# A change to a kernel

A Trainium2 kernel in raw Bass. Each change is traced through the code before it is run; then its result is given, and at the end why.

## The inputs

From the reference program:

~~~python
D_MODEL = 1024
BATCH = 1
SEQ = 256
DEPTH = 1
MEM_LEN = 256
W_A = D_MODEL
A_CONV = 3
W_B = D_MODEL
B_CONV = 31
X_HEADS = 4
X_HEAD_DIM = D_MODEL // X_HEADS
W_X = X_HEADS * X_HEAD_DIM
N_BRANCH = 3
N_IN = 3 * W_A + 2 * W_B + W_X + N_BRANCH * D_MODEL
SPLITS = [W_A, 2 * W_A, 3 * W_A, 3 * W_A + 2 * W_B, 3 * W_A + 2 * W_B + W_X]
N_GROUPS = 4
EXPERTS_PER_GROUP = 8
N_EXPERTS = N_GROUPS * EXPERTS_PER_GROUP
TOP_K_IN_GROUP = 2
D_FF_EXPERT = D_MODEL // 2
EPS = 1e-6
kernel_name = "hybrid_gated_conv_xattn_hmoe"
_drawn_inputs = setup_inputs
def setup_inputs(seed: int = 0) -> dict:
    key = jax.random.key(seed)
    ks = jax.random.split(key, 26)
    f32 = jnp.float32
    nrm = lambda k, shape, scale: jax.random.normal(k, shape, f32) * scale
    L, D = DEPTH, D_MODEL
    return {
        "x": nrm(ks[0], (BATCH, SEQ, D), 1.0),
        "mem": nrm(ks[1], (BATCH, MEM_LEN, D), 1.0),
        "mix_norm_g": 1.0 + nrm(ks[2], (L, D), 0.02),
        "mem_norm_g": 1.0 + nrm(ks[3], (L, D), 0.02),
        "w_in": nrm(ks[4], (L, D, N_IN), D ** -0.5),
        "b_gate": nrm(ks[5], (L, N_BRANCH * D), 0.02),
        "conv_a_w": nrm(ks[6], (L, A_CONV, W_A), A_CONV ** -0.5),
        "w_out_a": nrm(ks[7], (L, W_A, D), W_A ** -0.5),
        "b_glu": nrm(ks[8], (L, 2 * W_B), 0.02),
        "conv_b_w": nrm(ks[9], (L, B_CONV, W_B), B_CONV ** -0.5),
        "conv_b_b": nrm(ks[10], (L, W_B), 0.02),
        "ln_b_g": 1.0 + nrm(ks[11], (L, W_B), 0.02),
        "ln_b_b": nrm(ks[12], (L, W_B), 0.02),
        "w_out_b": nrm(ks[13], (L, W_B, D), W_B ** -0.5),
        "b_out_b": nrm(ks[14], (L, D), 0.02),
        "w_kv": nrm(ks[15], (L, D, 2 * W_X), D ** -0.5),
        "w_out_x": nrm(ks[16], (L, W_X, D), W_X ** -0.5),
        "w_o": nrm(ks[17], (L, D, D), D ** -0.5),
        "ffn_norm_g": 1.0 + nrm(ks[18], (L, D), 0.02),
        "w_group": nrm(ks[19], (L, D, N_GROUPS), D ** -0.5),
        "b_group": nrm(ks[20], (L, N_GROUPS), 0.01),
        "w_router": nrm(ks[21], (L, D, N_EXPERTS), D ** -0.5),
        "b_router": nrm(ks[22], (L, N_EXPERTS), 0.01),
        "w_gate_up": nrm(ks[23], (L, N_EXPERTS, D, 2 * D_FF_EXPERT), D ** -0.5),
        "w_down": nrm(ks[24], (L, N_EXPERTS, D_FF_EXPERT, D), D_FF_EXPERT ** -0.5),
        "final_norm_g": 1.0 + nrm(ks[25], (D,), 0.02),
    }
def setup_inputs(seed=0):
    import zlib
    import numpy as np
    out = dict(_drawn_inputs(seed))
    spreads = {}
    factors = {'mem_norm_g': 8.0,
     'b_gate': 5.542,
     'b_glu': 2.888,
     'conv_b_b': 2.955,
     'ln_b_g': 28.153,
     'ln_b_b': 24.594,
     'b_out_b': 19.254,
     'b_group': 50.04,
     'b_router': 36.1,
     'final_norm_g': 7.851,
     'ffn_norm_g': 6.869}
    for name, (base, spread) in spreads.items():
        noise = np.random.default_rng([zlib.crc32(name.encode()), seed]).standard_normal(out[name].shape)
        drawn = base * np.exp(spread * noise) if base else spread * noise
        out[name] = jnp.asarray(drawn.astype(out[name].dtype))
    for name, factor in factors.items():
        out[name] = (out[name] * factor).astype(out[name].dtype)
    return out
~~~

## The kernel

This version passes the check below. Parts that the changes do not touch are left out, as marked.

~~~python
import concourse.bass as bass
from concourse import mybir
from contextlib import ExitStack
D = 1024
T = 256
P = 128
KT = D // P
TT = T // P
HEADS = 4
HEAD_DIM = D // HEADS
TAPS_A = 3
TAPS_B = 31
GROUPS = 4
EPG = 8
E = GROUPS * EPG
FF = 512
EPS = 1e-6
SLOTS = 64
MAX_ROUNDS = T // SLOTS
PAIRS = E // 2
TURNS = PAIRS // 2
STEP = 12
# ... lines 23 to 37 left out
for _name, _n in (("ident", P), ("ones", P), ("before", P), ("fold", SLOTS), ("slot_row", P), ("desc_g", GROUPS), ("desc_e", E)):
# ... lines 39 to 52 left out
DENSE = 2 * N_UNITS
# ... lines 54 to 60 left out
r32 = mybir.dt.float32r
# ... lines 62 to 66 left out
def hybrid_moe_kernel(nc, x, mem, w_dense, w_experts, w_route, cols, rows, consts, out):
    ctx = ExitStack()
    with ctx:
        base = (nc.sbuf_base + 63) // 64 * 64
        def at(name, offset, shape, dt=f32):
            return nc.alloc_sbuf_tensor_at(name, [P] + shape, dt, offset=base + offset)
        KB = 1024
        raw = at("raw", 0, [RAW, UNIT])
        hi = at("hi", 96 * KB, [CONV, HALF], r32)
        lo = at("lo", 120 * KB, [CONV, HALF], r32)
        kT = at("kT", 64 * KB, [KT, T])
        v_sb = at("v_sb", 72 * KB, [TT, D])
        qT = at("qT", 80 * KB, [KT, T])
        probsT = at("probsT", 80 * KB, [HEADS, TT, T])
        mem_sb = at("mem_sb", 88 * KB, [TT, D])
        probs = at("probs", 88 * KB, [HEADS, TT, T])
        A0 = 144 * KB
        inA = at("inA", A0, [2, KT, T], r32)
        z_parts = at("z_parts", A0, [3, TT, D], bf16)
        inB = at("inB", A0 + 16 * KB, [2, KT, T], r32)
        ffn_row = at("ffn_row", A0 + 16 * KB, [D])
        route = at("route", A0 + 28 * KB, [768])
        xeT = at("xeT", A0 + 16 * KB, [2, KT, 2, 2 * SLOTS], r32)
        B0 = A0 + 32 * KB
        a_mid = at("a_mid", B0, [KT, T])
        merged = at("merged", B0, [KT, T])
        x2 = at("x2", B0, [TT, D])
        gate = at("gate", B0 + 8 * KB, [KT, T])
        zT = at("zT", B0 + 8 * KB, [KT, T])
        conv = at("conv", B0 + 16 * KB, [KT, T])
        x_again = at("x_again", B0 + 16 * KB, [TT, D])
        lo_last = at("lo_last", B0 + 8 * KB, [HALF], r32)
        hi_last = at("hi_last", B0 + 16 * KB, [HALF], r32)
        u_sb = at("u_sb", B0 + 24 * KB, [KT, T])
        x_sb = at("x_sb", B0 + 24 * KB, [TT, D])
        z_sb = at("z_sb", B0 + 24 * KB, [TT, D])
        hT = at("hT", B0, [4, 2, 2 * SLOTS], r32)
        y_hi = at("y_hi", B0 + 4 * KB, [D], r32)
        y_lo = [at("y_lo0", A0 + 14 * KB, [FF], r32), at("y_lo1", B0 + 30 * KB, [FF], r32)]
        gu_sb = at("gu_sb", B0 + 24 * KB, [2 * FF])
        silu_sb = at("silu_sb", B0 + 28 * KB, [4, 2, SLOTS])
        h_sb = silu_sb
# ... lines 109 to 118 stand in the diff
        ln_rstd = at("ln_rstd", S0 + 3 * KB, [T])
        S1 = S0 + 5 * KB
        cst = at("cst", S1, [N_CST])
        S2 = S1 + (4 * N_CST + 63) // 64 * 64
        col = at("col", S2, [N_COLS])
        S3 = S2 + (4 * N_COLS + 63) // 64 * 64
        route_w = at("route_w", S3, [(KT + 1) * (GROUPS + E)])
        wr = route_w[:, 0:KT * (GROUPS + E)].rearrange("p (k n) -> p k n", n=GROUPS + E)
        br = route_w[:, KT * (GROUPS + E):(KT + 1) * (GROUPS + E)]
        S4 = S3 + (4 * (KT + 1) * (GROUPS + E) + 63) // 64 * 64
        rank_tab = at("rank_tab", S4, [TT, (MAX_ROUNDS + 1) * PAIRS, 3])
        S5 = S4 + 4 * TT * (MAX_ROUNDS + 1) * PAIRS * 3
        comb = at("comb", S5, [TT, E, 4], bf16)
        S6 = S5 + 8 * TT * E
        stat = at("stat", S6, [24])
        comb_slot = at("comb_slot", S6 + 96, [2])
        loops = at("loops", S6 + 128, [2], i32)
        ps = ctx.enter_context(nc.psum_tensor("ps", [P, 8, 512], f32))
        def c_(name):
            return cst[:, CST[name][0]:CST[name][1]]
        ident, ones, before, fold = c_("ident"), c_("ones"), c_("before"), c_("fold")
        def vec(name, c, k=0):
            a = COL[name] + k * KT + c
            return col[:, a:a + 1]
        def sem(name):
            return ctx.enter_context(nc.semaphore(name))
        first_loaded = sem("first_loaded")
        raw_loaded = [sem(f"raw_loaded{s}") for s in range(RAW)]
        hi_made, lo_made, half_used = sem("hi_made"), sem("lo_made"), sem("half_used")
        bank_free = [sem(f"bank_free{b}") for b in range(RING)]
        x_loaded, mem_loaded, cst_loaded, col_loaded = map(sem, ("x_loaded", "mem_loaded", "cst_loaded", "col_loaded"))
        wr_loaded, ffn_loaded, final_loaded, xagain_loaded = map(sem, ("wr_loaded", "ffn_loaded", "final_loaded", "xagain_loaded"))
        sumsq, meansq, root, scaled, xT_turned, x_hi, x_lo = map(sem, ("sumsq", "meansq", "root", "scaled", "xT_turned", "x_hi", "x_lo"))
        memT_turned, mem_hi, mem_lo = map(sem, ("memT_turned", "mem_hi", "mem_lo"))
        glu_value, glu_gate, u_ready = map(sem, ("glu_value", "glu_gate", "u_ready"))
        a_value, a_cv, a_prod, a_hi, a_lo = map(sem, ("a_value", "a_cv", "a_prod", "a_hi", "a_lo"))
        gate_made, merged_a, merged_x, merged_all, merged_hi, merged_lo = map(
            sem, ("gate_made", "merged_a", "merged_x", "merged_all", "merged_hi", "merged_lo"))
        q_made, k_made, v_made = map(sem, ("q_made", "k_made", "v_made"))
        scored, score_max, exps, prob_made, probs_turned, probsT_made, attended, att_hi, att_lo = map(
            sem, ("scored", "score_max", "exps", "prob_made", "probs_turned", "probsT_made", "attended", "att_hi", "att_lo"))
        conv_step, ln_sum, ln_centred, ln_square, ln_sumsq, ln_var, ln_root, ln_scaled, b_silu, b_hi, b_lo = map(
            sem, ("conv_step", "ln_sum", "ln_centred", "ln_square", "ln_sumsq", "ln_var", "ln_root", "ln_scaled", "b_silu", "b_hi", "b_lo"))
        x2_made, z_made, z_part0, z_rest, z_part1, z_part2, zT_turned, zT_made, logits_done = map(
            sem, ("x2_made", "z_made", "z_part0", "z_rest", "z_part1", "z_part2", "zT_turned", "zT_made", "logits_done"))
        route_for_exp, route_exp, member_made, ranked, rank_made = map(
            sem, ("route_for_exp", "route_exp", "member_made", "ranked", "rank_made"))
        loops_made, comb_made = sem("loops_made"), sem("comb_made")
        pick_made, put_made, gathered, xeT_hi, xeT_made = map(sem, ("pick_made", "put_made", "gathered", "xeT_hi", "xeT_made"))
# ... lines 168 to 174 stand in the diff
        ident_made, w_o_done, inverses, pool_chain = map(sem, ("ident_made", "w_o_done", "inverses", "pool_chain"))
        dve_chain, warm_ready, warm_used = map(sem, ("dve_chain", "warm_ready", "warm_used"))
        ln_mean_made, ln_rstd_made, conv_summed, squares_summed = map(
            sem, ("ln_mean_made", "ln_rstd_made", "conv_summed", "squares_summed"))
        X2_BANK = (6, 0, 1, 0)
        LOGIT_BANK = (7, 6)
        Y = [ps[:, b, :] for b in range(4)]
        G0, G1 = ps[:, 4, :], ps[:, 5, :]
        DN = [ps[:, 6, :], ps[:, 7, :]]
        def sums(t):
            return ps[:, 2 * t:2 * t + 2, :].rearrange("p a b -> p (a b)")
        def raw_slot(u):
            return (u + 2) % RAW_DENSE, u // RAW_DENSE
        RAW_BASE = [0] * RAW
        for u in range(N_UNITS):
            RAW_BASE[raw_slot(u)[0]] += 1
        def expert_slot(m):
            return (m + 4) % RAW
        def raw_flat(slot, h):
            return raw[:, slot, h * HALF:(h + 1) * HALF]
        def raw_half(slot, h):
            return raw_flat(slot, h).rearrange("p (a b) -> p a b", b=T)
        def conv_half(buf, N):
            return buf[:, N % CONV, :].rearrange("p (a b) -> p a b", b=T)
# ... lines 199 to 213 left out
        def gathered_view():
            return ps[:, 6:8, :].rearrange("p a (c x s) -> p (a c) x s", x=2, s=SLOTS)
# ... lines 216 to 301 left out
        def _(act):
            def make_hi(N, slot, loaded, h):
# ... lines 304 to 307 left out
                if N >= CONV:
                    act.wait_ge(half_used, N - (CONV - 1))
                return nc.scalar.activation(conv_half(hi, N), raw_half(slot, h), ACT.Copy)
# ... lines 311 to 328 left out
            for c in range(KT):
                act.wait_ge(xT_turned, c // 2 + 1)
                nc.scalar.activation(inA[:, 0, c, :], ps[:, 4 + c // 2, (c % 2) * T:(c % 2 + 1) * T], ACT.Copy,
# ... lines 332 to 342 left out
            def mem_parts(pair_):
                for c in (2 * pair_, 2 * pair_ + 1):
                    act.wait_ge(memT_turned, pair_ + 1)
                    nc.scalar.activation(inB[:, 0, c, :], ps[:, 6 + pair_ % 2, (c % 2) * T:(c % 2 + 1) * T],
                                         ACT.Copy, scale=vec("mem_g", c)).then_inc(mem_hi, 1)
# ... lines 348 to 354 left out
            def turned_probs(h):
                act.wait_ge(probs_turned, h + 1)
                nc.scalar.activation(probsT[:, h, :, :].rearrange("p a b -> p (a b)"), ps[:, 6 + h % 2, :],
                                     ACT.Copy).then_inc(probsT_made, 1)
            def attention_hi(h):
                act.wait_ge(attended, h + 1)
                nc.scalar.activation(inB[:, 0, 2 * h:2 * h + 2, :].rearrange("p a b -> p (a b)"),
                                     ps[:, 6 + h % 2, :], ACT.Copy).then_inc(att_hi, 1)
# ... lines 363 to 375 left out
            def branch_b_hi():
                act.wait_ge(b_silu, KT)
                act.dma_start(x_again[:, :, :], x.rearrange("(t p) d -> p t d", p=P)).then_inc(xagain_loaded, 16)
                act.wait_ge(half_used, FIRST["out_x"] + 4)
                nc.scalar.activation(inB[:, 0, :, :], u_sb[:, :, :], ACT.Copy).then_inc(b_hi, 1)
            def expert_xeT(i, par):
                act.wait_ge(gathered, i + 1)
                nc.scalar.activation(xeT[:, par, :, :, 0:SLOTS], gathered_view(), ACT.Copy).then_inc(xeT_hi, 1)
# ... lines 384 to 388 left out
            def x2_turned(c2):
                act.wait_ge(zT_turned, c2 + 1)
                for k in range(2):
                    nc.scalar.activation(zT[:, 2 * c2 + k, :], ps[:, X2_BANK[c2], k * T:(k + 1) * T], ACT.Copy,
                                         scale=vec("ffn_g", 2 * c2 + k)).then_inc(zT_made, 1)
            def load_ffn_row():
                act.wait_ge(half_used, FIRST["w_o"])
# ... lines 396 to 409 left out
            for n in range(DENSE):
# ... lines 411 to 413 left out
                if name in ("glu_value", "glu_gate", "gate0", "gate1", "gate2", "a_value", "q", "k"):
                    act.wait_ge(half_used, n + 1)
                if name in ("glu_value", "glu_gate"):
                    dst = u_sb if name == "glu_value" else gate
                    fn = ACT.Identity if name == "glu_value" else ACT.Sigmoid
                    for k in range(2):
                        last = nc.scalar.activation(dst[:, 2 * q4 + k, :], bank[:, k * T:(k + 1) * T], fn,
                                                    bias=vec("b_glu", 2 * q4 + k, int(name == "glu_gate")))
                    last.then_inc(bank_free[b], 1)
                    act.wait_ge(bank_free[b], n // RING + 1)
                    act.sem_inc(glu_value if name == "glu_value" else glu_gate, 1)
                elif name in ("gate0", "gate1", "gate2"):
# ... lines 426 to 431 left out
                    for k in range(2):
                        last = nc.scalar.activation(gate[:, 2 * q4 + k, :], bank[:, k * T:(k + 1) * T], ACT.Sigmoid,
                                                    bias=vec("b_gate", 2 * q4 + k, int(name[-1])))
                    last.then_inc(bank_free[b], 1)
                    act.wait_ge(bank_free[b], n // RING + 1)
                    act.sem_inc(gate_made, 1)
                elif name in ("a_value", "q", "k"):
                    dst, made = {"a_value": (a_mid, a_value), "q": (qT, q_made), "k": (kT, k_made)}[name]
                    nc.scalar.activation(dst[:, two, :].rearrange("p a b -> p (a b)"), bank, ACT.Copy).then_inc(made, 1)
                    act.wait_ge(made, q4 + 1)
                    act.sem_inc(bank_free[b], 1)
                elif name == "a_b":
                    act.wait_ge(a_prod, q4 + 1)
                    nc.scalar.activation(inB[:, 0, two, :], gate[:, two, :], ACT.Copy).then_inc(a_hi, 1)
                elif name == "v" and n % 2 == 1:
                    act.wait_ge(half_used, n + 1)
                    g = q4 // 2
                    for t in range(TT):
                        nc.scalar.activation(v_sb[:, t, 512 * g:512 * g + 512], ps[:, (n - 1 + t) % RING, :],
                                             ACT.Copy).then_inc(bank_free[(n - 1 + t) % RING], 1)
# ... lines 452 to 454 left out
                elif name == "out_b":
                    act.wait_ge(merged_all, q4 + 1)
                    nc.scalar.activation(inA[:, 0, two, :], merged[:, two, :], ACT.Copy).then_inc(merged_hi, 1)
# ... lines 458 to 461 left out
            def expert_hi(j, at_half, k):
                m, N0 = (at_half + k) // 2, DENSE + at_half + k
                slot = expert_slot(m)
                act.wait_ge(raw_loaded[slot], 32 * j + 16 * (RAW_BASE[slot] + 1 + m // RAW))
                act.wait_ge(half_used, 2 * STEP * j + (N0 - CONV))
                nc.scalar.activation(expert_half(hi, N0), raw_flat(slot, k % 2), ACT.Copy).then_inc(hi_made, 1)
            x2_square(1, 0)
            act.wait_ge(warm_used, 1)
            nc.scalar.activation(stat[:, 23:24], stat[:, 23:24], ACT.Sqrt).then_inc(warm_used, 1)
            x2_square(1, 1)
            x2_turned(2)
            act.wait_ge(meansq, 3)
            nc.scalar.activation(stat[:, 6:8], stat[:, 4:6], ACT.Sqrt).then_inc(root, 1)
            x2_turned(3)
            for t in range(TT):
                act.wait_ge(z_made, t + 1)
                nc.scalar.activation(z_parts[:, 0, t, :], z_sb[:, t, :], ACT.Copy).then_inc(z_part0, 1)
            act.wait_ge(route_for_exp, 1)
            nc.scalar.activation(R["g_exp"], R["g_exp"], ACT.Exp).then_inc(route_exp, 1)
            act.wait_ge(z_rest, 1)
            nc.scalar.activation(z_parts[:, 1, 0, :], z_sb[:, 0, :], ACT.Copy).then_inc(z_part1, 1)
            dense_hi(DENSE + 2)
            act.wait_ge(z_rest, 2)
            nc.scalar.activation(z_parts[:, 1, 1, :], z_sb[:, 1, :], ACT.Copy).then_inc(z_part1, 1)
            act.wait_ge(route_for_exp, 2)
            nc.scalar.activation(R["diff"], R["diff"], ACT.Exp).then_inc(route_exp, 1)
            act.wait_ge(x2_made, 4)
            expert_hi(0, 0, 3)
# ... lines 490 to 498 stand in the diff
                    nc.scalar.activation(y_lo[g][:, :], DN[g], ACT.Copy).then_inc(y_lo_made, 1)
            def y_out(used):
                act.wait_ge(half_used, used)
                nc.scalar.activation(y_hi[:, :], ps[:, 6:8, :].rearrange("p a b -> p (a b)"), ACT.Copy).then_inc(y_hi_made, 1)
            def hT_hi(count):
                act.wait_ge(h_made, count)
                nc.scalar.activation(hT[:, :, :, 0:SLOTS], h_sb[:, :, :, :], ACT.Copy).then_inc(h_hi, 1)
            def step(j, r):
                start = isinstance(j, int) and j == 0 and r == 0
                i = 2 * j + r
                at_half = 0 if start else STEP * r - 4
                used = 2 * STEP * j + (DENSE + at_half)
                def more(*halves):
                    for k in halves:
                        expert_hi(j, at_half, k)
# ... lines 514 to 549 stand in the diff
                if not start:
                    more(11)
                act.wait_ge(gate_folded, i + 1)
                if not start:
                    act.wait_ge(h_lo, i)
                nc.scalar.activation(silu_sb[:, :, :, :].rearrange("p f x s -> p (f x s)"), G0, ACT.Silu).then_inc(silu_made, 1)
                if not start:
                    more(12, 13)
            step(0, 0)
            step(0, 1)
            act.wait_ge(loops_made, 1)
            last_turn = nc.scalar.value_load(loops[0:1, 0:1], min_val=TURNS - 1, max_val=MAX_ROUNDS * TURNS - 1)
            with act.Fori(1, last_turn + 1) as j:
                step(j, 0)
                step(j, 1)
            act.wait_ge(half_used, 2 * STEP * last_turn + (DENSE + 2 * STEP - 4))
            hT_hi(2 * last_turn + 2)
            y_out(2 * STEP * last_turn + (DENSE + 2 * STEP - 4))
            expert_hi(last_turn, 2 * STEP - 4, 2)
            y_out_lo(2 * last_turn + 1)
            expert_hi(last_turn, 2 * STEP - 4, 3)
            act.wait_ge(half_used, 2 * STEP * last_turn + (DENSE + 2 * STEP))
            for g in range(2):
                nc.scalar.activation(y_hi[:, g * 512:(g + 1) * 512], (G0, G1)[g], ACT.Copy).then_inc(last_hi, 1)
# ... lines 574 to 582 left out
        def _(dve):
# ... lines 584 to 714 left out
            for n in range(DENSE):
# ... lines 716 to 720 left out
                if name in ("a_c", "a_b", "out_a", "out_x", "out_b"):
                    dve.wait_ge(half_used, n + 1)
# ... lines 723 to 760 left out
                elif name == "w_o" and n % 2 == 1:
# ... lines 762 to 764 left out
                    for t in range(TT):
                        if t == 0:
                            dve.wait_ge(w_o_done, g + 1)
                        else:
                            dense_lo(n + 2)
                            dve.wait_ge(half_used, n + 1)
# ... lines 771 to 788 left out
            def expert_lo(j, at_half, k):
                m, N0 = (at_half + k) // 2, DENSE + at_half + k
# ... lines 791 to 844 left out
            def xeT_lo(i, par):
                dve.wait_ge(xeT_hi, i + 1)
                nc.vector.tensor_tensor(xeT[:, par, :, :, SLOTS:2 * SLOTS], gathered_view(),
                                        xeT[:, par, :, :, 0:SLOTS].bitcast(f32), ALU.subtract).then_inc(xeT_made, 1)
            def make_pick(par, q):
                slots = c_("slot_row")[:, 0:SLOTS].rearrange("p (t x s) -> p t x s", t=1, x=1).to_broadcast([P, TT, 3, SLOTS])
                of_slot = rank_tab[:, :, q, :].rearrange("p t o (x c) -> p t (o x) c", c=1).to_broadcast([P, TT, 3, SLOTS])
                nc.vector.tensor_tensor(pick2[:, par, :, :].rearrange("p t (x s) -> p t x s", s=SLOTS), slots, of_slot, ALU.is_equal).then_inc(pick_made, 1)
# ... lines 853 to 860 left out
            rank4 = rank.rearrange("p t (e x) -> p t e x", x=3)
            for x, of in enumerate((member[:, :, 0:PAIRS], member[:, :, PAIRS:E], member[:, :, 0:PAIRS])):
                ins = nc.vector.scalar_tensor_tensor(rank4[:, :, :, x], rk, 1.0, of, ALU.add, ALU.mult)
            link(ins)
            nc.vector.tensor_scalar(rank_tab[:, :, 0:PAIRS, :], rank4, -1.0, None, ALU.add).then_inc(rank_made, 1)
            dve.wait_ge(rank_made, 1)
            make_pick(0, slice(0, 1))
            make_pick(1, slice(1, 2))
            expert_lo(0, 0, 2)
            xeT_lo(0, 0)
            expert_lo(0, 0, 3)
            for r in range(1, MAX_ROUNDS + 1):
                ins = nc.vector.tensor_scalar(rank_tab[:, :, r * PAIRS:(r + 1) * PAIRS, :], rank4, -1.0 - float(SLOTS * r), None,
                                              ALU.add)
            link(ins)
            link(nc.vector.tensor_reduce(stat[:, 12:13], ps[:, 5, 2 * PAIRS:3 * PAIRS], AX.X, ALU.max))
            link(nc.vector.tensor_scalar(stat[:, 13:14], stat[:, 12:13], float(SLOTS), float(TURNS), ALU.is_gt, ALU.mult))
            for r in range(2, MAX_ROUNDS):
                link(nc.vector.tensor_scalar(stat[:, 14:15], stat[:, 12:13], float(SLOTS * r), float(TURNS), ALU.is_gt, ALU.mult))
                link(nc.vector.tensor_tensor(stat[:, 13:14], stat[:, 13:14], stat[:, 14:15], ALU.add))
            nc.vector.tensor_scalar(loops[:, 0:1], stat[:, 13:14], float(TURNS - 1), None, ALU.add).then_inc(loops_made, 1)
            def hT_lo(count):
                dve.wait_ge(h_made, count)
                dve.wait_ge(h_hi, count)
# ... lines 885 to 892 stand in the diff
                nc.vector.tensor_reduce(comb_slot[:, par:par + 1], parts[:, :, 0:3], AX.XY, ALU.add).then_inc(comb_slot_made, 1)
            def y_out_lo(g, bank, done):
                nc.vector.tensor_tensor(y_lo[g][:, :], bank, y_hi[:, g * 512:(g + 1) * 512].bitcast(f32),
                                        ALU.subtract).then_inc(done, 1)
            def step(j, r):
                first = isinstance(j, int)
                i = 2 * j + r
                start = first and i == 0
                at_half = 0 if start else STEP * r - 4
                def more(*halves):
                    for k in halves:
                        expert_lo(j, at_half, k)
# ... lines 905 to 917 stand in the diff
                    more(10, 11, 12)
                dve.wait_ge(silu_made, i + 1)
                dve.wait_ge(up_folded, i + 1)
                if not start:
                    dve.wait_ge(h_lo, i)
                up = G1[:, 0:4 * SLOTS].rearrange("p (f o s) -> p f o s", o=1, s=SLOTS).to_broadcast([P, 4, 2, SLOTS])
                nc.vector.tensor_tensor(h_sb[:, :, :, :], silu_sb[:, :, :, :], up, ALU.mult).then_inc(h_made, 1)
                if not start:
                    more(13)
            step(0, 0)
            step(0, 1)
            dve.wait_ge(loops_made, 1)
            last_turn = nc.vector.value_load(loops[0:1, 0:1], min_val=TURNS - 1, max_val=MAX_ROUNDS * TURNS - 1)
            with dve.Fori(1, last_turn + 1) as j:
                step(j, 0)
                step(j, 1)
            hT_lo(2 * last_turn + 2)
            expert_lo(last_turn, 2 * STEP - 4, 2)
            expert_lo(last_turn, 2 * STEP - 4, 3)
            dve.wait_ge(half_used, 2 * STEP * last_turn + (DENSE + 2 * STEP))
            for g in range(2):
                dve.wait_ge(last_hi, g + 1)
                y_out_lo(g, (G0, G1)[g], last_lo)
# ... lines 941 to 947 left out
        def _(pe):
            mm = nc.tensor.matmul
            pe.wait_ge(cst_loaded, 16)
            def turn(dst_bank, src, done):
                for k in range(2):
                    for t in range(TT):
                        last = nc.tensor.transpose(ps[:, dst_bank, k * T + t * P:k * T + (t + 1) * P], src(t, k), ident)
                last.then_inc(done, 1)
# ... lines 956 to 963 left out
            def columns(N, acts, arriving=False):
                w_hi, w_lo = conv_half(hi, N), conv_half(lo, N)
                for c in range(2):
                    dst = ps[:, N % RING, c * T:(c + 1) * T]
                    for k in range(KT):
                        if arriving and c == 0:
                            pe.wait_ge(x_lo, k + 1)
                        mm(dst, w_hi[:, k, c * P:(c + 1) * P], acts[:, 0, k, :], start=(k == 0), stop=False)
                        mm(dst, w_hi[:, k, c * P:(c + 1) * P], acts[:, 1, k, :], start=False, stop=False)
                        last = mm(dst, w_lo[:, k, c * P:(c + 1) * P], acts[:, 0, k, :], start=False, stop=(k == KT - 1))
                last.then_inc(half_used, 1)
            def contraction(N, acts, tile_done=None, between=lambda: None):
# ... lines 976 to 978 left out
                for t in range(TT):
                    dst = ps[:, (N - h + t) % RING, :]
                    for k in range(4):
                        tok = slice(t * P, (t + 1) * P)
                        first, end = h == 0 and k == 0, h == 1 and k == 3
                        mm(dst, acts[:, 0, 4 * h + k, tok], w_hi[:, k, :], start=first, stop=False, skip_group_check=True)
                        mm(dst, acts[:, 1, 4 * h + k, tok], w_hi[:, k, :], start=False, stop=False, skip_group_check=True)
                        last = mm(dst, acts[:, 0, 4 * h + k, tok], w_lo[:, k, :], start=False, stop=end, skip_group_check=True)
                    if tile_done and h == 1 and t == 0:
                        last.then_inc(tile_done, 1)
                    if t == 0:
                        between()
                last.then_inc(half_used, 1)
# ... lines 992 to 999 left out
            def scores(h):
# ... lines 1001 to 1006 left out
                for t in range(TT):
                    for c in range(2):
                        last = mm(ps[:, 6 + h % 2, t * T:(t + 1) * T], qT[:, 2 * h + c, t * P:(t + 1) * P],
                                  kT[:, 2 * h + c, :], start=(c == 0), stop=(c == 1))
                last.then_inc(scored, 1)
            def turn_probs(h):
# ... lines 1013 to 1017 left out
                for m in range(TT):
                    for t in range(TT):
                        last = nc.tensor.transpose(ps[:, 6 + h % 2, m * T + t * P:m * T + (t + 1) * P],
                                                   probs[:, h, t, m * P:(m + 1) * P], ident)
                last.then_inc(probs_turned, 1)
            def attend(h):
# ... lines 1024 to 1027 left out
                for c in range(2):
                    for m in range(TT):
                        last = mm(ps[:, 6 + h % 2, c * T:(c + 1) * T],
                                  v_sb[:, m, (2 * h + c) * P:(2 * h + c + 1) * P], probsT[:, h, m, :],
                                  start=(m == 0), stop=(m == TT - 1))
                last.then_inc(attended, 1)
# ... lines 1034 to 1037 left out
            def channel_sum(bank, tile_sum, ready, done):
                pe.wait_ge(ready, 1)
                mm(ps[:, bank, 0:T], ones, tile_sum, start=True, stop=True).then_inc(done, 1)
            def logits(g):
# ... lines 1042 to 1045 left out
                for c in range(4 * g, 4 * g + 4):
                    pe.wait_ge(zT_made, c + 1)
                    for t in range(TT):
                        last = mm(ps[:, LOGIT_BANK[t], 0:GROUPS + E], zT[:, c, t * P:(t + 1) * P], wr[:, c, :],
                                  start=(c == 0), stop=(c == KT - 1), skip_group_check=True)
                if g == 1:
                    last.then_inc(logits_done, 1)
# ... lines 1053 to 1088 left out
            def seed(b):
                g = b % 2
                mm(Y[b], ident, x2[:, b // 2, g * 512:(g + 1) * 512], start=True, stop=False,
                   skip_group_check=True)
# ... lines 1093 to 1096 left out
            mm(ps[:, 5, 0:PAIRS], before, either[:, 0, :], start=True, stop=True)
            mm(ps[:, 5, PAIRS:2 * PAIRS], ones, either[:, 0, :], start=True, stop=False)
            mm(ps[:, 5, PAIRS:2 * PAIRS], before, either[:, 1, :], start=False, stop=True)
            mm(ps[:, 5, 2 * PAIRS:3 * PAIRS], ones, either[:, 0, :], start=True, stop=False)
            mm(ps[:, 5, 2 * PAIRS:3 * PAIRS], ones, either[:, 1, :], start=False, stop=True).then_inc(ranked, 1)
            def gather(i, par, tiles=range(KT)):
                pe.wait_ge(pick_made, i + 1)
                for c in tiles:
                    dst = ps[:, 6 + c // 4, c % 4 * 2 * SLOTS:(c % 4 + 1) * 2 * SLOTS]
                    for k in range(3 * TT):
                        part_, t = k // TT, k % TT
                        if isinstance(i, int) and i == 0 and c == 0:
                            pe.wait_ge((z_part0, z_part1, z_part2)[part_], t + 1)
                        last = mm(dst, z_parts[:, part_, t, c * P:(c + 1) * P],
                                  pick2[:, par, t, 0:2 * SLOTS],
                                  start=(k == 0 and c % 4 == 0), stop=(k == 3 * TT - 1), skip_group_check=True)
                if c == KT - 1:
                    last.then_inc(gathered, 1)
            def gate_or_up(j, at_half, k, par):
                N = DENSE + at_half + k
                pe.wait_ge(lo_made, 2 * STEP * j + (N + 1))
                dst = G0 if k < 4 else G1
                for kt in range(4):
                    for w in (hi, lo):
                        last = mm(dst, xeT[:, par, 4 * (k % 2) + kt, k // 2 % 2, :], expert_half(w, N)[:, kt * 512:(kt + 1) * 512],
                                  start=(k % 4 == 0 and kt == 0 and w is hi),
                                  stop=(k % 4 == 3 and kt == 3 and w is lo), skip_group_check=True)
                last.then_inc(half_used, 1)
            def down(j, at_half, k, x, DN=DN):
                N = DENSE + at_half + k
                h = k % 2
                pe.wait_ge(lo_made, 2 * STEP * j + (N + 1))
                for kt in range(2):
                    for w in (hi, lo):
                        for g in range(2):
                            a = kt * D + g * 512
                            last = mm(DN[g], hT[:, 2 * h + kt, x, :], expert_half(w, N)[:, a:a + 512],
                                      start=(x == 0 and h == 0 and kt == 0 and w is hi),
                                      stop=(x == 1 and h == 1 and kt == 1 and w is lo), skip_group_check=True)
                last.then_inc(half_used, 1)
            def combine(par, tiles=range(TT)):
                for t in tiles:
                    for g in range(2):
                        for y in (y_hi[:, g * 512:(g + 1) * 512], y_lo[g][:, :]):
                            last = mm(Y[2 * t + g], put[:, par, t * P:(t + 1) * P], y,
                                      start=False, stop=False, skip_group_check=True)
                    last.then_inc(combined, 1)
            def y_remainder(count):
                pe.wait_ge(y_hi_made, count)
                for g in range(2):
# ... lines 1147 to 1159 stand in the diff
            def step(j, r, q):
                first = isinstance(j, int)
                i = 2 * j + r
                start = first and i == 0
                at_half = 0 if start else STEP * r - 4
                pe.wait_ge(xeT_made, i + 1)
                if not start:
# ... lines 1167 to 1190 stand in the diff
                for t in range(TT):
                    if start and t == 0:
                        pe.wait_ge(comb_made, 1)
                        pe.wait_ge(ident_made, 1)
                    for x in range(2):
                        mm(G0[:, 0:8], picked(t, x),
                           comb[:, t, :, :].rearrange("p (x q) k -> p x q k", x=2)[:, :, q, :].rearrange("p x o k -> p x (o k)"),
# ... lines 1198 to 1210 stand in the diff
                pe.wait_ge(put_made, i + 1)
                for f in range(FF // P):
                    last = mm(G0[:, f * 2 * SLOTS:(f + 1) * 2 * SLOTS], gu_sb[:, f * P:(f + 1) * P],
                              fold2[:, :, :].rearrange("p x s -> p (x s)"), start=True, stop=True, skip_group_check=True)
                last.then_inc(gate_folded, 1)
                if not start:
                    pe.wait_ge(xeT_made, i + 2)
                    pe.wait_ge(h_lo, i)
                    down(j, at_half, 8, 0)
                    down(j, at_half, 9, 0)
                pe.wait_ge(up_out, i + 1)
                for f in range(FF // P):
                    last = mm(G1[:, f * SLOTS:(f + 1) * SLOTS], gu_sb[:, FF + f * P:FF + (f + 1) * P], fold,
                              start=True, stop=True, skip_group_check=True)
                last.then_inc(up_folded, 1)
                if not start:
                    down(j, at_half, 10, 1)
                    down(j, at_half, 11, 1)
            step(0, 0, slice(0, 1))
            step(0, 1, slice(1, 2))
            last_turn = nc.tensor.value_load(loops[0:1, 0:1], min_val=TURNS - 1, max_val=MAX_ROUNDS * TURNS - 1)
            with pe.Fori(1, last_turn + 1) as j:
                step(j, 0, bass.ds(j % TURNS * 2, 1))
                step(j, 1, bass.ds(j % TURNS * 2 + 1, 1))
# ... lines 1235 to 1238 left out
            down(last_turn, 2 * STEP - 4, 0, 0, (G0, G1))
            down(last_turn, 2 * STEP - 4, 1, 0, (G0, G1))
            down(last_turn, 2 * STEP - 4, 2, 1, (G0, G1))
            pe.wait_ge(put_made, 2 * last_turn + 1)
            pe.wait_ge(y_lo_made, 4 * last_turn + 2)
            combine(0)
            down(last_turn, 2 * STEP - 4, 3, 1, (G0, G1))
            pe.wait_ge(put_made, 2 * last_turn + 2)
            pe.wait_ge(last_lo, 2)
            combine(1)
def kernel(x, mem, mix_norm_g, mem_norm_g, w_in, b_gate, conv_a_w, w_out_a, b_glu,
# ... lines 1250 to 1262 left out
    put_const("fold", np.concatenate([np.eye(SLOTS), np.eye(SLOTS)]))
    put_const("slot_row", np.arange(P) % SLOTS)
# ... lines 1265 to 1294 left out
~~~

## The check

Each version is built for the chip and then run in the instruction-level simulator with its race detector on. The run must end, and the outputs must be finite and agree with the reference within bounds. A version can fail by a data race, a semaphore race, a deadlock, NaN or inf, wrong values, a read of memory that it has not written, or a refusal by the build. The simulator fills memory that was never written with NaN and refuses most reads of bytes that still belong to an earlier tile. The race detector takes semaphore waits and drains, with what follows from them, as order. Queue order serves between TensorE's matmuls and transposes, except in the row-tile case below; on another engine it does not order a compute instruction's write after an earlier compute instruction's read, whatever the distance. It also counts as data races, when nothing orders them, two engines on one PSUM bank and 32-partition quadrant, reads included; two matmuls from different row tiles of one tiling mode into one bank and quadrant; and two Pool instructions in which different Q7 cores both read or both write the same 16 partitions, the cores being counted from each operand's start partition. A wait on an engine's compute instruction covers its earlier compute instructions. Most reads of SBUF or PSUM bytes last written under another tensor's name are refused, padding included.

## Change 1, to the kernel above

~~~diff
--- before.py
+++ after.py
@@ -109,10 +109,11 @@
         x3 = at("x3", B0 + 24 * KB, [TT, D])
         S0 = B0 + 32 * KB
         pick2 = at("pick2", S0, [2, TT, 3 * SLOTS], bf16)
-        put = at("put", A0 + 12 * KB, [2, T], r32)
         ident_bf = at("ident_bf", S0 + 2 * KB, [P], bf16)
-        fold2 = at("fold2", S0 + 2 * KB + 512, [2, SLOTS])
-        minus_ident = at("minus_ident", S0 + 4 * KB, [P], r32)
+        fold2 = at("fold2", S0 + 2 * KB + 256, [2, SLOTS])
+        put_parts = at("put_parts", S0 + 2 * KB + 768, [2, 8 + T], r32)
+        put = put_parts[:, :, 8:8 + T]
+        minus_ident = at("minus_ident", S0 + KB + 512, [P], r32)
         part = at("part", S0, [2, T])
         square_out = at("square_out", S0, [512])
         ln_mean = at("ln_mean", S0 + 2 * KB, [T])
@@ -168,7 +169,7 @@
         gate_out, up_out, slotted, comb_slot_made = map(sem, ("gate_out", "up_out", "slotted", "comb_slot_made"))
         fold2_made, gate_folded, up_folded = map(sem, ("fold2_made", "gate_folded", "up_folded"))
         silu_made, h_made, h_hi, h_lo = map(sem, ("silu_made", "h_made", "h_hi", "h_lo"))
-        xeT_rest, y_rest = sem("xeT_rest"), sem("y_rest")
+        y_rest = sem("y_rest")
         y_hi_made, y_lo_made, combined = map(sem, ("y_hi_made", "y_lo_made", "combined"))
         sumsq3, out_made, stored = map(sem, ("sumsq3", "out_made", "stored"))
         last_hi, last_lo = sem("last_hi"), sem("last_lo")
@@ -490,9 +491,6 @@
             nc.scalar.activation(ident_bf[:, :], ident, ACT.Copy).then_inc(ident_made, 1)
             nc.scalar.activation(minus_ident[:, :], ident, ACT.Copy, scale=-1.0).then_inc(ident_made, 1)
             expert_xeT(0, 0)
-            def expert_xeT_lo(i, par):
-                act.wait_ge(xeT_rest, i)
-                nc.scalar.activation(xeT[:, par, :, :, SLOTS:2 * SLOTS], gathered_view(), ACT.Copy).then_inc(xeT_made, 1)
             def y_out_lo(count):
                 act.wait_ge(y_rest, count)
                 for g in range(2):
@@ -514,36 +512,34 @@
                 if start:
                     more(4, 5, 6)
                 else:
-                    more(2)
+                    more(2, 3)
                     if not isinstance(j, int):
                         y_out(used)
-                    more(3, 4)
+                    more(4)
+                    if not isinstance(j, int):
+                        y_out_lo(i - 1)
+                    more(5, 6)
                     act.wait_ge(half_used, used)
                     hT_hi(i)
-                    more(5, 6)
-                    if not isinstance(j, int):
-                        y_out_lo(i - 1)
+                more(7)
                 act.wait_ge(half_used, used + 4)
                 if not start:
                     act.wait_ge(gate_folded, i)
                 nc.scalar.activation(gu_sb[:, 0:FF], G0, ACT.Copy).then_inc(gate_out, 1)
                 if start:
-                    more(7)
                     act.wait_ge(comb_made, 1)
                     act.wait_ge(loops_made, 1)
                 else:
-                    more(7, 8)
+                    more(8)
                 expert_xeT(i + 1, (r + 1) % 2)
+                act.wait_ge(slotted, i + 1)
+                nc.scalar.activation(put_parts[:, r, :], G0[:, 0:8 + T], ACT.Copy).then_inc(put_made, 1)
+                if start:
+                    more(8, 9)
+                else:
+                    more(9, 10)
+                act.wait_ge(half_used, used + 8)
                 act.wait_ge(comb_slot_made, i + 1)
-                act.wait_ge(slotted, i + 1)
-                nc.scalar.activation(put[:, r, :], G0[:, T:2 * T], ACT.Copy).then_inc(put_made, 1)
-                if start:
-                    more(8)
-                more(9)
-                expert_xeT_lo(i + 1, (r + 1) % 2)
-                if not start:
-                    more(10)
-                act.wait_ge(half_used, used + 8)
                 if not start:
                     act.wait_ge(up_folded, i)
                 nc.scalar.activation(gu_sb[:, FF:2 * FF], G1, ACT.Copy, scale=comb_slot[:, r:r + 1]).then_inc(up_out, 1)
@@ -885,8 +881,8 @@
                 nc.vector.tensor_tensor(hT[:, :, :, SLOTS:2 * SLOTS], h_sb[:, :, :, :], hT[:, :, :, 0:SLOTS].bitcast(f32),
                                         ALU.subtract).then_inc(h_lo, 1)
             def slot_weights(i, par):
-                dve.wait_ge(slotted, i + 1)
-                parts = G0[:, 0:8].rearrange("p (x k) -> p x k", x=2)
+                dve.wait_ge(put_made, i + 1)
+                parts = put_parts[:, par, 0:8].bitcast(f32).rearrange("p (x k) -> p x k", x=2)
                 nc.vector.tensor_tensor(fold2[:, :, :],
                                         fold.rearrange("p (o s) -> p o s", o=1).to_broadcast([P, 2, SLOTS]),
                                         parts[:, :, 3:4].to_broadcast([P, 2, SLOTS]), ALU.mult).then_inc(fold2_made, 1)
@@ -905,13 +901,14 @@
                 if start:
                     more(4, 5, 6, 7)
                 else:
-                    more(2)
-                    more(3, 4)
-                    hT_lo(i)
-                    more(5, 6, 7, 8)
+                    more(2, 3)
+                    more(4, 5, 6, 7, 8)
+                xeT_lo(i + 1, (r + 1) % 2)
                 slot_weights(i, r)
                 if start:
                     more(8)
+                else:
+                    hT_lo(i)
                 more(9)
                 make_pick(r, slice(r + 2, r + 3) if first else bass.ds(2 * j + (r + 2), 1))
                 if not start:
@@ -1147,13 +1144,6 @@
                     last = mm(DN[g], minus_ident[:, :], y_hi[:, g * 512:(g + 1) * 512], start=False, stop=True,
                               skip_group_check=True)
                 last.then_inc(y_rest, 1)
-            def xeT_remainder(i, par):
-                pe.wait_ge(xeT_hi, i + 1)
-                for a in range(2):
-                    last = mm(DN[a], minus_ident[:, :],
-                              xeT[:, par, 4 * a:4 * a + 4, :, 0:SLOTS].rearrange("p c x s -> p (c x) s"),
-                              start=False, stop=True, skip_group_check=True)
-                last.then_inc(xeT_rest, 1)
             seed(2)
             gather(0, 0)
             seed(3)
@@ -1167,24 +1157,24 @@
                     pe.wait_ge(silu_made, i)
                 gate_or_up(j, at_half, 0, r)
                 gate_or_up(j, at_half, 1, r)
-                gate_or_up(j, at_half, 2, r)
                 if not first:
                     y_remainder(i - 1)
-                gate_or_up(j, at_half, 3, r)
+                gate_or_up(j, at_half, 2, r)
                 if not first:
                     pe.wait_ge(put_made, i - 1)
                     pe.wait_ge(y_lo_made, 2 * i - 2)
                     combine(r, (0,))
+                gate_or_up(j, at_half, 3, r)
+                if not first:
+                    combine(r, (1,))
+                gather(i + 1, (r + 1) % 2, (0, 1, 2, 3))
                 if not start:
                     pe.wait_ge(h_made, i)
                 else:
                     pe.wait_ge(loops_made, 1)
                 gate_or_up(j, at_half, 4, r)
-                if not first:
-                    combine(r, (1,))
-                gather(i + 1, (r + 1) % 2, (0, 1, 2))
+                gather(i + 1, (r + 1) % 2, (4, 5, 6, 7))
                 gate_or_up(j, at_half, 5, r)
-                gather(i + 1, (r + 1) % 2, (3, 4, 5, 6, 7))
                 pe.wait_ge(gate_out, i + 1)
                 def picked(t, x):
                     return pick2[:, r, t, x * SLOTS:(x + 2) * SLOTS]
@@ -1198,13 +1188,10 @@
                            start=(t == 0 and x == 0), stop=(t == TT - 1 and x == 1), skip_group_check=True)
                 for t in range(TT):
                     for x in range(2):
-                        last = mm(G0[:, T + t * P:T + (t + 1) * P], picked(t, x), ident_bf[:, :],
+                        last = mm(G0[:, 8 + t * P:8 + (t + 1) * P], picked(t, x), ident_bf[:, :],
                                   start=(x == 0), stop=(x == 1), skip_group_check=True)
                 last.then_inc(slotted, 1)
                 gate_or_up(j, at_half, 6, r)
-                if start:
-                    pe.wait_ge(ident_made, 2)
-                xeT_remainder(i + 1, (r + 1) % 2)
                 gate_or_up(j, at_half, 7, r)
                 pe.wait_ge(fold2_made, i + 1)
                 pe.wait_ge(comb_slot_made, i + 1)
~~~

### Trace

1. The hunks, in order.
 - Allocations: `put` leaves A0+12 KB and becomes a slice of the new `put_parts` [2, 264] r32. `fold2` and `minus_ident` move inside S0.
 - Semaphores: `xeT_rest` goes.
 - ACT: `expert_xeT_lo` goes. `step` reorders the `more`, `y_out_lo` and `hT_hi` calls, and copies G0[:, 0:264] into `put_parts`.
 - DVE: `slot_weights` reads `put_parts` after `put_made` instead of G0 after `slotted`. `xeT_lo` now runs in every step, and `hT_lo` runs later.
 - PE: `xeT_remainder` goes with its wait on `ident_made` 2. `y_remainder`, `combine` and `gather` move. The ident product lands at G0 column 8 instead of 256.

2. Bytes from S0.
 - `pick2` is 2·2·192·2 = 1536, so 0..1536. `minus_ident` is 1536..2048. `ident_bf` is 2048..2304. `fold2` is 2304..2816. `put_parts` is 2·264·4 = 2112, so 2816..4928.
 - S1 is at 5120, so these five do not overlap.
 - Older names there are `part` and `square_out` (0..2048), `ln_mean` and `ln_rstd` (2048..4096).

3. Can `square_out` or `part` collide with the new `minus_ident`?
 - The ACT write of `minus_ident` follows the `x2_square` calls and `act.wait_ge(meansq, 3)`, which comes after those sums are consumed. The body of `x2_square` is left out.
 - `part` belongs to the `out_x` and `out_b` stages and the LN arrays to branch B, before the x2, z and route chain on which ACT has waited.
 - All 512 bytes are rewritten under the new name before PE reads them. The final squares are left out; `pick2` in the same 2 KB has PE readers as late as the last step. Nothing printed breaks the order.

4. The wait on `ident_made` 2 is gone. Does PE read `minus_ident` unordered?
 - The remaining printed reader is `y_remainder`, which starts with `pe.wait_ge(y_hi_made, count)`.
 - `y_hi_made` is incremented by ACT's `y_out`, long after the `minus_ident` write on ACT. A wait on an engine's compute instruction covers its earlier compute instructions, so this closes. `ident_bf` keeps its wait on `ident_made` 1.

5. `xeT_made` counts.
 - DVE alone now increments it: `xeT_lo(0, 0)` gives 1, and step i gives i+2. PE waits i+1 at entry and i+2 before `down`. These agree.
 - `xeT_lo` waits `xeT_hi` i+2, so ACT's read of banks 6 and 7 is over before DVE reads them.
 - The xeT buffer's old readers, the step i-1 gates, precede `gathered` i+2 in PE order, which ACT awaited.
 - In step 0, par 1 covers `route` at A0+28 KB. ACT waits `comb_made` and `loops_made` before `expert_xeT(1, 1)`, and DVE follows through `xeT_hi`.

6. Banks 6 and 7 in step i ≥ 2.
 - ACT's `y_out` waits `half_used` used, covering the prior `down` 11. PE's `y_remainder(i-1)` waits `y_hi_made` i-1; at i=2 that is 1, the first `y_out`.
 - It adds with start False on bits set by `down`, and nothing has written the banks in between.
 - ACT's `y_out_lo` then reads. PE waits `y_lo_made` 2i-2 (2 at i=2) before `combine(r, (0,))`, hence before `gather`.
 - `gather` tiles 0..3 are all in bank 6 and 4..7 in bank 7, with start at c=0 and c=4. The split around half 4 touches only G1 between them.
 - Step 1 skips the y work; the entry wait on `xeT_made` 2 covers the previous reads. `down` 8 waits `xeT_made` i+2. No bank conflict here.

7. Bank 4 (G0).
 - `gate_out` clears ACT's read before the slot products. The eight-column group is closed before the ident group's start clears the bank's bits; the Trainium skill's PSUM page says such a clear leaves data alone.
 - For t=1 the start again clears bits only; t=0 at 8..136 is finished, and t=1 fills 136..264. The whole copied range is written.
 - ACT waits `slotted`, and PE waits `put_made` before the fold products overwrite G0. DVE no longer touches G0 here.

8. `put_parts[:, r]` hazards.
 - The rewrite in step i must follow `combine(r)` for pair i-2. Both tiles are issued before the slot products whose `slotted` ACT awaits, and PE matmuls complete in program order.
 - DVE's read of columns 0..8 in step i-2 ends with `comb_slot_made` i-1, which ACT awaited in that step.
 - `make_pick(r)` overwrites `pick2[r]` after `slot_weights`; `put_made` implies `slotted`, so PE's reads are over.

9. Does r32 rounding harm columns 0..8?
 - One token fills a slot of the pair through `either`, so each value looks like one picked bf16 entry of `comb` or zero. The ident product is 0 or 1. The construction of `comb` is left out, but its dtype is bf16 and `pick2` is 0/1.
 - The kernel uses r32 as the high half of a split, so it should hold a bf16 significand. The Trainium skill does not give r32's width. Three parts are summed afterwards in fp32, as before.

10. Legality.
 - The ACT copy is PSUM to SBUF over 264 columns. DVE takes two SBUF inputs starting at partition 0. `put` starts 32 bytes into a row, element aligned, and is written as r32 for the matmul. `xeT_lo` has one PSUM input and was already in use.

11. Deadlock, middle step, four conversion buffers implied by N0-CONV (CONV = 24 KB / 8 KB = 3, plus the `hi_last` and `lo_last` names).
 - Halves 0 and 1 come from the previous step. ACT `more(2, 3)` needs used-1 and used; then `y_out`; `more(4)` needs used+1 (half 0 consumed).
 - PE uses 0 and 1, then `y_remainder`; ACT `y_out_lo`, then `more(5, 6)` needing used+2 and used+3. Half 2 needs nothing from 5 or 6. PE `combine` then has its y_lo; half 3 is used.
 - ACT `hT_hi`, `more(7)` with used+4, `gate_out`. PE `gather`, then half 4 with `h_made` i from the previous step. ACT `more(8)` needs used+5: available. DVE converts 4..8 alongside.
 - PE `gather` 4..7 lets ACT do `expert_xeT` and DVE `xeT_lo`. PE half 5, then slots; ACT `put_parts`; DVE `slot_weights`, `hT_lo`.
 - ACT `more(9, 10)` need used+6 and used+7: halves 5 and 6, whose lo parts exist. Half 7 gives used+8. `comb_slot_made` needs only `put_made`, so `up_out` follows.
 - PE fold needs `fold2_made` and `put_made`: present. `down` 8 has `xeT_made` i+2, `h_lo` i and lo 8; ACT's later 12 and 13 need used+9 and used+10, `down` 8 and 9. `down` 10 and 11 follow `up_folded`. No cycle.

12. First and last trips.
 - Start: ACT makes 4..7, then 8 and 9 needing DENSE+5 and DENSE+6; DVE does 4..7, `xeT_lo`, `slot_weights`, 8, 9. Step 1 begins at half 8, so its halves 0 and 1 exist.
 - Step 1: `hT_hi(1)` and `hT_lo(1)` wait `h_made` 1 from step 0.
 - Last: after i = 2·last_turn+1, `y_hi_made` is i-1 and `y_lo_made` 4·last_turn; the tail waits 4·last_turn+2 after one more `y_out_lo`. Lines 1235-1238 are left out.

13. `hT_lo` moved later.
 - It waits `h_hi`, and ACT issued `hT_hi` only after `half_used` used, so the old `down` reads are over. `silu_sb` is overwritten only after `h_lo` i, which also follows ACT's own read of `h_sb`. Closed.

14. Weighing. No printed line gives a fault. The riskiest new access is DVE's read of `put_parts[:, par, 0:8]`, with the `pick2` rewrite behind it; `dve.wait_ge(put_made, i + 1)`, on top of ACT's wait for `slotted`, orders both. The residual doubt is left-out code around `square_out`. The forecast is a pass.

Verdict before the run: it passes the check (chance of passing: 88 in 100).

### Result

The version passed the check. It also gave the right result on a Trainium2 chip.

## Why change 1 passed

A near version failed with a data race:

~~~text
PsumBankConflict: PSUM bank conflict (core 0): Activation READ(ps) and the earlier DVE READ(ps) both use PSUM bank 4, partitions 0-31, and nothing orders them: the earlier instruction is DVE instruction #505 and engine Activation is only synchronized with DVE instructions through #500.
Prior Instruction I-2388 : DVE TensorReduce out=[dt.float32@comb_slot_98_set:[[2, 128], [1, 1]]] in=[dt.float32@ps_set+2048:[[4096, 128], [4, 2], [1, 3]]] op=AluOpType.add axis=AxisListType.XY  update:S[comb_slot_made]++1
[cut]
~~~

From that version to this one:

~~~diff
--- before.py
+++ after.py
@@ -110,8 +110,9 @@
         S0 = B0 + 32 * KB
         pick2 = at("pick2", S0, [2, TT, 3 * SLOTS], bf16)
-        put = at("put", A0 + 12 * KB, [2, T], r32)
         ident_bf = at("ident_bf", S0 + 2 * KB, [P], bf16)
-        fold2 = at("fold2", S0 + 2 * KB + 512, [2, SLOTS])
-        minus_ident = at("minus_ident", S0 + 4 * KB, [P], r32)
+        fold2 = at("fold2", S0 + 2 * KB + 256, [2, SLOTS])
+        put_parts = at("put_parts", S0 + 2 * KB + 768, [2, 8 + T], r32)
+        put = put_parts[:, :, 8:8 + T]
+        minus_ident = at("minus_ident", S0 + KB + 512, [P], r32)
         part = at("part", S0, [2, T])
         square_out = at("square_out", S0, [512])
@@ -533,5 +534,5 @@
                 expert_xeT(i + 1, (r + 1) % 2)
                 act.wait_ge(slotted, i + 1)
-                nc.scalar.activation(put[:, r, :], G0[:, T:2 * T], ACT.Copy).then_inc(put_made, 1)
+                nc.scalar.activation(put_parts[:, r, :], G0[:, 0:8 + T], ACT.Copy).then_inc(put_made, 1)
                 if start:
                     more(8, 9)
@@ -881,6 +882,6 @@
                                         ALU.subtract).then_inc(h_lo, 1)
             def slot_weights(i, par):
-                dve.wait_ge(slotted, i + 1)
-                parts = G0[:, 0:8].rearrange("p (x k) -> p x k", x=2)
+                dve.wait_ge(put_made, i + 1)
+                parts = put_parts[:, par, 0:8].bitcast(f32).rearrange("p (x k) -> p x k", x=2)
                 nc.vector.tensor_tensor(fold2[:, :, :],
                                         fold.rearrange("p (o s) -> p o s", o=1).to_broadcast([P, 2, SLOTS]),
@@ -1188,5 +1189,5 @@
                 for t in range(TT):
                     for x in range(2):
-                        last = mm(G0[:, T + t * P:T + (t + 1) * P], picked(t, x), ident_bf[:, :],
+                        last = mm(G0[:, 8 + t * P:8 + (t + 1) * P], picked(t, x), ident_bf[:, :],
                                   start=(x == 0), stop=(x == 1), skip_group_check=True)
                 last.then_inc(slotted, 1)
~~~

The easiest place to break was bank 4, which holds `G0`. In the kernel before the change, ACT's copy for `put` and DVE's `slot_weights` both read `G0` after `slotted`. There `act.wait_ge(comb_slot_made, i + 1)` stood ahead of the ACT copy and kept the two reads apart.

The change moves that wait down, ahead of the `up_out` copy. The near version did the same and left DVE reading `parts = G0[:, 0:8]`. Its message names the DVE TensorReduce at `ps_set+2048`, bank 4 column 0, as the earlier read. The ACT instruction is cut from the message; it is likely the `put` copy.

The passing version lets ACT take all of `G0[:, 0:8 + T]` in one read. The ident product moves to column 8 so that the range is contiguous. DVE then reads SBUF: `dve.wait_ge(put_made, i + 1)` and `put_parts[:, par, 0:8]`. `slot_weights` no longer reads bank 4, and PE waits on `put_made` before it overwrites `G0`.

The rule comes from the message and from the Trainium skill's PSUM page: two engines on one bank and quadrant need an order, reads against reads included. That page reports ScalarE and VectorE reads colliding on trn2. No chip run of the near version is shown.

The trace in hindsight. The forecast was right. Steps 7 and 8 decided it: "DVE no longer touches G0 here", with PE waiting on `put_made`, and ACT's rewrite of `put_parts` coming after the old `combine` and `comb_slot_made`. Step 14 names `put_made`, which orders the SBUF read after ACT's copy; the shared bank is cleared by DVE reading `put_parts` instead of `G0`, which step 7 has.



Step 3 rested on the left-out `x2_square` and final-square code, step 9 on the left-out construction of `comb` and a guess at the width of r32, and step 12 on lines left out before the tail. The pass shows no race around `minus_ident` in the simulator and values within bounds there and on the chip. It does not establish the width of r32.

To carry over. When a wait that kept two engines' reads of one PSUM bank apart is moved later, check that one engine now does the only read, or that a new wait orders the two.
